# A change to a kernel

A Trainium2 kernel in Tile for eight cores. Each change is traced through the code before it is run; then its result is given, and at the end why.

## The inputs

From the reference program:

~~~python
D_MODEL = 2048
BATCH = 1
SEQ = 256
DEPTH = 1
CHUNK = 64
HEAD_DIM = 64
D_SSD = D_MODEL
D_RWKV = D_MODEL
D_MIX = D_SSD + D_RWKV
SSD_HEADS = D_SSD // HEAD_DIM
SSD_GROUPS = 4
SSD_HPG = SSD_HEADS // SSD_GROUPS
SSD_STATE = 128
CONV_WIDTH = 4
D_XBC = D_SSD + 2 * SSD_GROUPS * SSD_STATE
RWKV_HEADS = D_RWKV // HEAD_DIM
DECAY_LORA = 96
AAA_LORA = 96
GATE_LORA = 256
D_RWKV_IN = 3 * D_RWKV + DECAY_LORA + AAA_LORA + GATE_LORA
D_IN = D_SSD + D_XBC + SSD_HEADS + D_RWKV_IN
D_FF = -(-8 * D_MODEL // (3 * 256)) * 256
RMS_EPS = 1e-6
GATED_NORM_EPS = 1e-5
GN_EPS = 64e-5
kernel_name = "hymba_style_ssd_rwkv7_hybrid_block"
_first_inputs = setup_float32
_narrow_inputs = setup_float32
~~~

The reference program's inputs, by name, type and shape, before any split over the cores:

~~~text
x: bfloat16 [1, 256, 2048]
norm1_g: bfloat16 [1, 2048]
w_in: bfloat16 [1, 2048, 11744]
ssd_conv_w: bfloat16 [1, 4, 3072]
ssd_conv_b: bfloat16 [1, 3072]
ssd_dt_bias: bfloat16 [1, 32]
ssd_A_log: bfloat16 [1, 32]
ssd_D: bfloat16 [1, 32]
ssd_norm_g: bfloat16 [1, 2048]
rwkv_mu: bfloat16 [1, 6592]
rwkv_w0: bfloat16 [1, 2048]
rwkv_w2: bfloat16 [1, 96, 2048]
rwkv_a0: bfloat16 [1, 2048]
rwkv_a2: bfloat16 [1, 96, 2048]
rwkv_g2: bfloat16 [1, 256, 2048]
rwkv_k_k: bfloat16 [1, 2048]
rwkv_k_a: bfloat16 [1, 2048]
rwkv_r_k: bfloat16 [1, 2048]
rwkv_gn_w: bfloat16 [1, 2048]
rwkv_gn_b: bfloat16 [1, 2048]
w_out: bfloat16 [1, 4096, 2048]
norm2_g: bfloat16 [1, 2048]
w_gate: bfloat16 [1, 2048, 5632]
w_up: bfloat16 [1, 2048, 5632]
w_down: bfloat16 [1, 5632, 2048]
norm_f_g: bfloat16 [2048]
~~~

## The kernel

This version passes the check below. Parts that the changes do not touch are left out, as marked.

~~~python
import numpy as np
import ml_dtypes
import concourse.bass as bass
import concourse.tile as tile
from concourse import mybir
F32 = mybir.dt.float32
BF = mybir.dt.bfloat16
AF = mybir.ActivationFunctionType
OP = mybir.AluOpType
AX = mybir.AxisListType
GROUPS = [list(range(8))]
ALL8 = ("core_a", "core_b", "hbm")
D = 2048
O_Z, O_XS, O_B, O_C, O_DT = 0, 2048, 4096, 4608, 5120
O_R = 5152
O_K, O_V, O_L = O_R + 2048, O_R + 4096, O_R + 6144
DC = 0.6065306597126334
PR_G1, PR_MU, PR_MUL = 0, 8, 11
PR_W0, PR_A0, PR_KK, PR_KA, PR_RK, PR_CBX, PR_CWX, PR_CBB, PR_CWB, PR_SNG = 0, 1, 2, 3, 4, 5, 6, 10, 11, 15
def input_shard_spec():
    s8 = (None, ALL8)
    return {
        "ssd_dt_bias": s8, "ssd_A_log": s8, "ssd_D": s8, "ssd_norm_g": s8,
        "rwkv_w0": s8, "rwkv_a0": s8, "rwkv_k_k": s8, "rwkv_k_a": s8, "rwkv_r_k": s8,
        "rwkv_gn_w": s8, "rwkv_gn_b": s8,
        "rwkv_w2": (None, None, ALL8), "rwkv_a2": (None, None, ALL8), "rwkv_g2": (None, None, ALL8),
        "w_gate": (None, None, ALL8), "w_up": (None, None, ALL8), "w_down": (None, ALL8, None),
    }
# ... lines 29 to 31 left out
    def add(name, a):
        off[name] = (sum(c.shape[1] for c in cols), a.shape[1])
        cols.append(a.astype(np.float32))
# ... lines 35 to 51 left out
def kernel(tc, ins, outs):
    nc = tc.nc
    out = outs[0]
    V, S, G, T, SP = nc.vector, nc.scalar, nc.gpsimd, nc.tensor, nc.sync
# ... lines 56 to 65 left out
    with ExitStack() as es:
# ... lines 67 to 74 left out
        def psA(name, shape=(128, 512), dt=F32):
            return pA.tile(list(shape), dt, name=name, tag="a")
        def psB(name, shape=(128, 512), dt=F32):
            return pB.tile(list(shape), dt, name=name, tag="b")
        def st(name, shape, dt=BF):
            return wp.tile(list(shape), dt, name=name)
        def st0(name, shape, dt=BF):
            return p0.tile(list(shape), dt, name=name)
        def stt(tag, name, shape, dt=BF, bufs=2):
            return wp.tile(list(shape), dt, name=name, tag=tag, bufs=bufs)
        def wtile(name, shape, off, dt=BF):
            return wt.tile(list(shape), dt, name=name, offset=off)
        O_WL, O_X, O_XT = 49152, 49152 + 2304, 49152 + 2304 + 8192
        O_LOR, O_CS = O_XT + 8192, O_XT + 12288
        def after(a, b):
            tc.add_manual_dep(a.ins, b.ins.name, mybir.DependencyInfo(mybir.DependencyClass.Sync, mybir.DependencyReason.DATA), reason="pace")
        x = ins["x"]
        x_sb = wtile("x_sb", [128, 2, D], O_X)
        xT = wtile("xT", [128, 16, 256], O_XT)
# ... lines 94 to 104 left out
        S.dma_start(out=cst[:, 0:130], in_=c_dram[:, 0:130])
        S.dma_start(out=prow[PR_G1:PR_G1 + 8, :], in_=ins["norm1_g"][0, :].rearrange("(r c) -> r c", c=256))
        def C(name):
            o, n = coff[name]
            return cst[:, o:o + n]
        ident = C("ident")
        pid = SP.partition_id()
        grp = pid // 2
# ... lines 113 to 120 left out
        def wload(name, base):
            t = wtile(name, [128, 16, 256], len(wreg) * 8192)
            wreg[name] = t
            ds = []
            for q in range(2):
                ds.append(SP.dma_start(out=t[:, q * 8:(q + 1) * 8, :], in_=w_in[:, q * 8:(q + 1) * 8, bass.ds(pid * 256 + base, 256)]))
            return t, ds
        wK, _ = wload("wK", O_K)
        wR, _ = wload("wR", O_R)
        G.dma_start(out=small[64:68, 0:1], in_=ins["ssd_dt_bias"][0, :].unsqueeze(1))
        G.dma_start(out=small[64:68, 1:2], in_=ins["ssd_A_log"][0, :].unsqueeze(1))
        for r, n in ((PR_W0, "rwkv_w0"), (PR_A0, "rwkv_a0"), (PR_KK, "rwkv_k_k"), (PR_KA, "rwkv_k_a"), (PR_RK, "rwkv_r_k")):
            G.dma_start(out=prow2[r:r + 1, :], in_=ins[n][:, :])
# ... lines 134 to 150 left out
        V.memset(nh[:], -0.5)
        def rsqrt(dst, src, scale, eps, n, behind=None):
            ts = V.tensor_scalar(dst, src, scale, eps, op0=OP.mult, op1=OP.add)
            if behind is not None:
                after(ts, behind)
            return G.tensor_tensor(dst, dst, nh[:, 0:n], op=OP.pow)
# ... lines 157 to 160 left out
        u = x_sb
        xj = xT[:].rearrange("p a b -> p (a b)")
        HD = D // 2
        S.activation(xj[:, 0:HD], x_sb[:, 0, 0:HD], AF.Square, accum_out=ss[:, 0, 0:1])
        V.tensor_tensor_reduce(out=xj[:, HD:D], in0=x_sb[:, 0, HD:], in1=x_sb[:, 0, HD:], scale=1.0, scalar=0.0,
                               op0=OP.mult, op1=OP.add, accum_out=ss[:, 0, 1:2])
        S.activation(xj[:, D:2 * D], x_sb[:, 1, :], AF.Square, accum_out=ss[:, 1, 0:1])
        V.tensor_tensor(sc[:, 0:1], ss[:, 0, 0:1], ss[:, 0, 1:2], op=OP.add)
        pow0 = rsqrt(rs[:, 0:1], sc[:, 0:1], 1.0 / D, 1e-6, 1)
        def gset(dst, val):
            after(G.memset(dst, val), pow0)
        pcp = psB("pcp", [128, 2, 32], BF)
        for i in range(2):
            T.transpose(pcp[:, i, :], prow[:, i * 128:(i + 1) * 128], ident[0:32, 0:32])
        pca = st("pca", [128, 2, 32], F32)
        V.tensor_copy(pca[:], pcp[:])
        pda = st("pda", [128, 2, 4], F32)
        V.tensor_scalar(pda[:], pca[:, :, PR_MU:PR_MU + 4], -1.0, 1.0, op0=OP.mult, op1=OP.add)
        for tt in range(2):
            tps = []
            for hf in range(2):
                us_ = u[:, tt, hf * HD:(hf + 1) * HD], x_sb[:, tt, hf * HD:(hf + 1) * HD]
                if tt and hf:
                    S.activation(*us_, AF.Copy, scale=rs[:, tt:tt + 1])
                else:
                    ul = V.tensor_scalar(*us_, rs[:, tt:tt + 1], None, op0=OP.mult)
                tp = psA("tp", [128, 8, 128], BF)
                for k in range(8):
                    T.transpose(tp[:, k, :], u[:, tt, (hf * 8 + k) * 128:(hf * 8 + k + 1) * 128], ident)
                tps.append(tp)
            if tt == 0:
                rsqrt(rs[:, 1:2], ss[:, 1, 0:1], 1.0 / D, 1e-6, 1, ul)
            for hf in range(2):
                tp = tps[hf]
                for q in range(2):
                    r0 = PR_G1 + hf * 4
                    na = 0 if q == 0 or tt == 0 else 4
                    for k in range(na):
                        S.activation(xT[:, hf * 8 + 1 + 2 * k, tt * 128:(tt + 1) * 128], tp[:, 1 + 2 * k, :], AF.Copy, scale=pca[:, 1, r0 + k:r0 + k + 1])
                    if na < 4:
                        b0 = q + 2 * na
                        V.tensor_tensor(
                            xT[:, hf * 8 + b0:hf * 8 + 8:2, tt * 128:(tt + 1) * 128], tp[:, b0:8:2, :],
                            pca[:, q, r0 + na:r0 + 4].unsqueeze(2).to_broadcast([128, 4 - na, 128]), op=OP.mult)
        def proj(ps, w, c0, m=128, ks=range(16)):
            for k in ks:
                T.matmul(ps[0:m, :], w[:, k, c0:c0 + m], xT[:, k, :], start=(k == 0), stop=(k == 15))
        def shift_gen(name, w, row, r, pss=None):
            a = stt("sha", name + "_a", [128, 2, 256])
            b = stt("shb", name + "_b", [128, 2, 257])
            V.memset(b[:, :, 0:1], 0.0)
            for i in range(2):
                if pss:
                    ps = pss[i]
                else:
                    ps = psA(name + "ps", [128, 256])
                    proj(ps, w, i * 128, ks=range(8))
                    yield
                    proj(ps, w, i * 128, ks=range(8, 16))
                S.activation(a[:, i, :], ps[:], AF.Copy, scale=pda[:, i, row:row + 1])
                V.tensor_scalar(b[:, i, 1:257], ps[:], pca[:, i, PR_MU + row:PR_MU + row + 1], None, op0=OP.mult)
                V.tensor_tensor(r[:, i, :], a[:, i, :], b[:, i, 0:256], op=OP.add)
                yield
        psL = psA("psL", [128, 256])
        psK = [psA("k0ps", [128, 256]) for _ in range(2)]
        lk = ((psL, wL, 0, 68), (psK[0], wK, 0, 128), (psK[1], wK, 128, 128))
        for tt, b in ((0, 0), (0, 1), (1, 0), (0, 2), (1, 1), (1, 2)):
            ps, w, c0, m = lk[b]
            cols = slice(tt * 128, tt * 128 + 128)
            for k in range(16):
                T.matmul(ps[0:m, cols], w[:, k, c0:c0 + m], xT[:, k, cols], start=(k == 0), stop=(k == 15))
        lb = st("lb", [64, 257])
        V.memset(lb[:, 0:1], 0.0)
# ... lines 234 to 254 left out
        def P(i, r):
            return pc[:, i, r:r + 1]
        pcp = psB("pcp2", [128, 2, 32], BF)
        for i in range(2):
            tr = T.transpose(pcp[:, i, :], prow2[:, i * 128:(i + 1) * 128], ident[0:32, 0:32])
            if i == 0:
                after(tr, lo_done)
# ... lines 262 to 270 left out
        for tt in range(2):
# ... lines 272 to 277 left out
        for t in (tw, ad, sg):
            gset(t[64:128], 0.0)
        got_lora = S.activation(tw[0:64], lor[:, 5:7, :], AF.Tanh)
        V.tensor_copy(ad[0:64], lor[:, 4:6, :])
        late = []
        def ld(dst, src, paced=None):
            d = SP.dma_start(out=dst, in_=src)
            late.append(d)
            after(d, lo_done)
            return d
# ... lines 288 to 294 left out
        def rowb(name, src):
            t = st(name, [128, 256])
            ld(t[:], src.partition_broadcast(128))
            return t
        gnw = rowb("gnw", ins["rwkv_gn_w"][0, :])
        gnb = rowb("gnb", ins["rwkv_gn_b"][0, :])
        wZ, zd = wload("wZ", O_Z)
        Dr = st("Dr", [128, 4])
        ld(Dr[:], ins["ssd_D"][0, :].partition_broadcast(128))
# ... lines 304 to 315 left out
        def ldb(dst, src):
            d = SP.dma_start(out=dst, in_=src)
            after(d, big[-2])
            big.append(d)
        wO = st0("wO", [128, 4, D])
        wg = ins["w_gate"][0].rearrange("(k p) c -> p k c", p=128)
# ... lines 322 to 324 left out
        def load_gu(q, j, dep=None):
            w = (wg, wu)[j]
            t = wtile("wF%d%d" % (q, j), [128, 8, 704], (q * 2 + j) * 11264)
            wGU.append(t)
            for s in range(2):
                ldb(t[:, s * 4:s * 4 + 4, :], w[:, q * 8 + s * 4:q * 8 + s * 4 + 4, :])
                if dep is not None:
                    after(big[-1], dep)
        def load_down(dep):
            wD.extend(wtile("wD%d" % j, [128, D], O_XT + (j - 4) * 4096) for j in (4, 5))
            G.memset(wD[5][64:128, :], 0.0)
            for j in range(6):
                n = 128 if j < 5 else 64
                ldb(wD[j][0:n, :], ins["w_down"][0][j * 128:j * 128 + n, :])
                after(big[-1], dep)
# ... lines 340 to 342 left out
        next(gR)
        pcp = psB("pcp3", [128, 2, 32], BF)
        for i in range(2):
            tr = T.transpose(pcp[:, i, :], prow3[:, i * 128:(i + 1) * 128], ident[0:32, 0:32])
        V.tensor_copy(pc[:, :, 5:32], pcp[:, :, 5:32])
        V.tensor_scalar(hcb[:, :, 0:1], pc[:, :, PR_CBX:PR_CBX + 1], 0.5, None, op0=OP.mult)
        V.tensor_scalar(hcb[:, :, 1:2], pc[:, :, PR_CBB:PR_CBB + 1], 0.5, None, op0=OP.mult)
        dgs = {}
        def diagonals(cwr, i, eng):
            for j in range(4):
                dgs[cwr, i, j] = dg = stt("cvd", "cvd%d%d%d" % (cwr, i, j), [128, 128], bufs=9)
                eng.tensor_scalar(dg[:], ident, P(i, cwr + j), None, op0=OP.mult)
        thw = wtile("thw", [128, 2, 256], O_CS, F32)
        tha = st("tha", [128, 2, 256])
# ... lines 357 to 370 left out
        def halves(t, i):
            return t[:, i, :].rearrange("p (b c) -> p b c", b=2)
        for i in range(2):
            for j in range(2):
                T.matmul(pw[:, i, :], w2p[:, j, i * 128:(i + 1) * 128], tw[:, j, :], start=(j == 0), stop=(j == 1))
            S.activation(thw[:, i, :], pw[:, i, :], AF.Tanh, scale=0.5, bias=pd[:, i, 4:5])
            V.tensor_scalar(thw[:, i, :], thw[:, i, :], 0.5, 0.5, op0=OP.mult, op1=OP.add)
            V.tensor_tensor_scan(cs[:, i].rearrange("p b c -> p (b c)"), rst[:, 0:2, :].rearrange("p a b -> p (a b)"),
                                 thw[:, i, :], 0.0, op0=OP.mult, op1=OP.add)
        for i in range(2):
            for j in range(2):
                T.matmul(pa[:, i, :], a2p[:, j, i * 128:(i + 1) * 128], ad[:, j, :], start=(j == 0), stop=(j == 1))
            S.activation(tha[:, i, :], pa[:, i, :], AF.Tanh, scale=0.5, bias=pd[:, i, 5:6])
        for i in range(2):
            S.activation(Wc[:, i, :, 2:130], cs[:, i], AF.Exp, scale=-DC)
            V.scalar_tensor_tensor(bh[:, i, :], tha[:, i, :], 1.0, kkr[:, i, :], op0=OP.add, op1=OP.mult)
            S.activation(Wi[:, i], cs[:, i], AF.Exp, scale=DC)
            for e in range(2):
                sl = slice(e * 64, e * 64 + 64)
                V.tensor_tensor(arz[sl, 2 * i + e, :, 0, :], halves(kkr, i)[sl], Wc[sl, i, :, 1:129], op=OP.mult)
            V.scalar_tensor_tensor(halves(bh, i), halves(bh, i), -0.5, Wi[:, i], op0=OP.mult, op1=OP.mult)
        dcol_i = S.activation(dcol[:], cs[:, :, 0, 127], AF.Exp, scale=-DC)
        next(gR)
        next(gR, None)
        for r, i in ((PR_CWB, 0), (PR_CWX, 0), (PR_CWX, 1)):
            diagonals(r, i, G)
        def c4(t):
            return t[:].rearrange("p a (b c) -> p a b c", b=2)
        rk = st("rk", [128, 2, 256])
        def prep():
            for i in range(2):
                S.activation(kp[:, i, :], tha[:, i, :], AF.Identity, scale=pd[:, i, 6:7], bias=pd[:, i, 7:8])
            V.tensor_tensor(kp[:], kp[:], kk0[:], op=OP.mult)
            V.tensor_tensor(c4(kh), c4(kp), Wi[:], op=OP.mult)
            for e in range(2):
                sl = slice(e * 64, e * 64 + 64)
                V.tensor_tensor(arz[sl, e::2, :, 1, :], c4(rr)[sl], Wc[sl, :, :, 2:130], op=OP.mult)
            G.tensor_tensor(ar[:, :, 1, 0, :], c4(kkr)[:, :, 1], Wc[:, :, 1, 1:129], op=OP.mult)
            G.tensor_tensor(ar[:, :, 1, 1, :], c4(rr)[:, :, 1], Wc[:, :, 1, 2:130], op=OP.mult)
            after(S.activation(sg[0:64], lor[:, 0:4, :], AF.Tanh, scale=0.5), dcol_i)
        def bc4(name):
            return C(name).unsqueeze(1).to_broadcast([128, 4, 128])
        def ev(eng, dst, src):
            if eng is S:
                S.activation(dst, src, AF.Copy)
            else:
                V.tensor_copy(dst, src)
        Ak, Rk, Rb, P2, P2T, Mo2 = {}, {}, {}, {}, {}, {}
        def score(name, c, src, ar_):
            ps = psB(name, [128, 4, 128])
            for h in range(4):
                T.matmul(ps[:, h, :], src[:, h // 2, c * 128:c * 128 + 128], arz[:, h, c, ar_, :], start=True, stop=True)
            return ps
        def mm4(name, l, r):
            ps = psB(name, [128, 4, 128])
            for h in range(4):
                T.matmul(ps[:, h, :], l[:, h, :], r[:, h, :], start=True, stop=True)
            return ps
        def sb4(name):
            return stt("ch", name, [128, 4, 128], bufs=15)
        def mask_scores(slow, c, dst, ps, mask, scaled=False):
            if slow:
                for h in range(4):
                    if scaled:
                        S.activation(dst[:, h, :], ps[:, h, :], AF.Copy, scale=rn2[:, c, h:h + 1])
                if not scaled:
                    S.activation(dst[:], ps[:], AF.Copy)
                G.tensor_tensor(dst[:], dst[:], bc4(mask), op=OP.mult)
            elif scaled:
                for h in range(4):
                    V.scalar_tensor_tensor(dst[:, h, :], ps[:, h, :], rn2[:, c, h:h + 1], C(mask), op0=OP.mult, op1=OP.mult)
            else:
                V.tensor_tensor(dst[:], ps[:], bc4(mask), op=OP.mult)
        def rk_score(c, masked):
            pr_ = score("sR", c, kh, 1)
            Rk[c] = wtile("Rk%d" % c, [128, 4, 128], O_X + 5120 + c * 2048)
            masked(Rk[c], pr_, "u")
        def rb_score(c, masked):
            pb_ = score("sB", c, bh, 1)
            Rb[c] = st("Rb%d" % c, [128, 4, 128])
            masked(Rb[c], pb_, "u", True)
        def fast_masked(*a):
            mask_scores(False, 0, *a)
        def slow_masked(*a):
            mask_scores(True, 1, *a)
        def chain(c):
            slow = c == 1
            def copy(eng, dst, src):
                if slow or eng is S:
                    S.activation(dst, src, AF.Copy)
                else:
                    V.tensor_copy(dst, src)
            def masked(*a):
                mask_scores(slow, c, *a)
            def mm4add(name, l, r, q, dst):
                ps = psB(name, [128, 4, 128])
                for h in range(4):
                    T.matmul(ps[:, h, :], l[:, h, :], r[:, h, :], start=True, stop=not slow)
                    if slow:
                        T.matmul(ps[:, h, :], ident, q[:, h, :] if q else ident, start=False, stop=True)
                if slow:
                    S.activation(dst[:], ps[:], AF.Copy)
                else:
                    V.tensor_tensor(dst[:], ps[:], q[:] if q else bc4("ident"), op=OP.add)
            pm_ = score("sM", c, bh, 0)
            Mf = sb4("Mf%d" % c)
            for h in range(4):
                if h % 2 or slow:
                    S.activation(Mf[:, h, :], pm_[:, h, :], AF.Copy, scale=rn2[:, c, h:h + 1])
                else:
                    V.tensor_scalar(Mf[:, h, :], pm_[:, h, :], rn2[:, c, h:h + 1], None, op0=OP.mult)
# ... lines 482 to 486 left out
            masked(Ak[c], pk_, "su")
            pt_ = psB("sN", [128, 4, 128], BF)
            for h in range(4):
                T.transpose(pt_[:, h, :], M1[:, h, :], ident)
            N1 = sb4("Nd%d" % c)
            S.activation(N1[:], pt_[:], AF.Copy)
            (G if slow else V).tensor_tensor(Q1[:], M1[:], bc4("ident"), op=OP.add)
            Mo = []
            for lv, b in enumerate((16, 32, 64)):
                m = wtile("Mo%d_%d" % (c, lv), [128, 4, 128], O_WL + c * 1024) if lv == 0 else st("Mo%d_%d" % (c, lv), [128, 4, 128])
                gset(m[:], 0.0)
                for s0 in range(0, 128, 2 * b):
                    G.tensor_copy(m[s0:s0 + b, :, s0 + b:s0 + 2 * b], Mf[s0:s0 + b, :, s0 + b:s0 + 2 * b])
                Mo.append(m)
            Mo2[c] = Mo[2]
            yield
# ... lines 503 to 518 left out
            PT = sb4("PT0_%d" % c)
# ... lines 520 to 525 left out
            for lv in range(2):
                z = mm4("z1", Mo[lv], PT)
                ZT = sb4("ZT%d_%d" % (lv, c))
                copy(S, ZT[:], z[:])
                yield
                if lv == 0:
                    PTn = sb4("PT%d_%d" % (lv + 1, c))
                    mm4add("z3", Pc, ZT, PT, PTn)
                    PT = PTn
# ... lines 535 to 538 left out
            P2[c] = Pc
        def tokmajor(name, src, tt, scale=None):
            tp = psA(name + "p", [128, 4, 64], BF)
            for i in range(2):
                T.transpose(tp[:, 2 * i:2 * i + 2, :], src[:, i, tt * 128:(tt + 1) * 128], ident)
            d = st(name, [128, 4, 64])
            if scale is None:
                S.activation(d[:], tp[:], AF.Copy)
            else:
                V.tensor_tensor(d[:], tp[:], scale.unsqueeze(2).to_broadcast([128, 4, 64]), op=OP.mult)
            return d
        vt, kt, bt, A1, A2 = {}, {}, {}, {}, {}
        bon = st("bon", [128, 2, 4], F32)
        def rwkv_side():
# ... lines 553 to 558 left out
            yield
            pbn = psA("pbn", [128, 2, 4])
            for tt in range(2):
                for i in range(2):
# ... lines 563 to 567 left out
            for tt in range(2):
                pg = psA("pg", [128, 256])
                for j in range(4):
                    T.matmul(pg[:], sg[:, 3 - j, tt * 128:(tt + 1) * 128], g2p[:, j, :], start=(j == 0), stop=(j == 3))
                g_sb = st("g_sb%d" % tt, [128, 256])
                S.activation(g_sb[:], pg[:], AF.Copy)
                gsb[tt] = g_sb
                yield
        gsb = {}
        def gates():
            for tt in range(2):
                g_sb = gsb[tt]
                a1, a2 = st("a1_%d" % tt, [128, 256]), st("a2_%d" % tt, [128, 4, 64])
                after(G.tensor_tensor(a1[:], g_sb[:], gnw[:], op=OP.mult), conv_done[0])
                after(G.tensor_tensor(a2[:], vt[tt][:], bon[:, tt, :].unsqueeze(2).to_broadcast([128, 4, 64]), op=OP.mult), conv_done[0])
                a2f = a2[:].rearrange("p a b -> p (a b)")
                G.tensor_tensor(a2f, a2f, gnb[:], op=OP.add)
                G.tensor_tensor(a2f, a2f, g_sb[:], op=OP.mult)
                A1[tt], A2[tt] = a1, a2
# ... lines 587 to 590 left out
        def conv_proj(name, w, i, cwr, box):
            ps = psA(name + "ps", [128, 256])
            proj(ps, w, i * 128, ks=range(8))
            yield
            proj(ps, w, i * 128, ks=range(8, 16))
            e = stt("cve", name + "_e", [128, 260])
            V.memset(e[:, 0:4], 0.0)
            S.activation(e[:, 4:260], ps[:], AF.Copy)
            box.append((name, i, e, cwr))
            yield
        conv_done = []
        def conv_silu(box, hc, res):
            name, i, e, cwr = box.pop(0)
            pcv = psA(name + "cv", [128, 256])
            for j in range(4):
                T.matmul(pcv[:], dgs[cwr, i, j][:], e[:, 1 + j:257 + j], start=(j == 0), stop=(j == 3))
            th, hx = stt("cvt", name + "_t", [128, 256]), stt("cvh", name + "_h", [128, 256])
            S.activation(th[:], pcv[:], AF.Tanh, scale=0.5, bias=hcb[:, i, hc:hc + 1])
            S.activation(hx[:], pcv[:], AF.Identity, scale=0.5, bias=hcb[:, i, hc:hc + 1])
            yield
            o = st(name, [128, 256])
            conv_done[:] = [V.scalar_tensor_tensor(o[:], th[:], 1.0, hx[:], op0=OP.add, op1=OP.mult)]
            res.append(o)
        dtas = [st("dta", [128, 256])]
        def softplus():
# ... lines 616 to 623 left out
            G.tensor_copy(dtt[96:100, :], adt[64:68, :])
            dta = dtas[0]
            gset(dta[:], 0.0)
            G.tensor_copy(dta[64:68, :], adt[64:68, :])
            G.tensor_tensor(adt[64:68, :], adt[64:68, :], dta[64:68, :], op=OP.subtract)
            G.tensor_copy(dta[96:100, :], dta[64:68, :])
            G.tensor_copy(dta[64:68, :], adt[64:68, :])
            G.tensor_tensor(dta[32:36, :], adt[64:68, :], dta[64:68, :], op=OP.subtract)
        dcl = st("dcl", [128, 2, 2, 4], F32)
        def dt_columns():
            for tt in range(2):
                tp = psA("dtp", [128, 128])
                T.transpose(tp[:], dtt[:, tt * 128:(tt + 1) * 128], c32[:, 0:128])
                V.tensor_copy(dcl[:, tt, 0, :], tp[:, 64:68])
                V.tensor_scalar(dcl[:, tt, 1, :], tp[:, 96:100], -1.0, None, op0=OP.mult)
        def ssd():
            box = []
            yield from conv_proj("BC", wBC, 0, PR_CWB, box)
            bc = []
            xg = conv_proj("xs0", wX, 0, PR_CWX, box)
            next(xg)
            yield
            yield from conv_silu(box, 1, bc)
            mine = bc[0]
            bcr = wtile("bcr", [128, 8, 256], O_CS)
            with tc.collective(replica_groups=GROUPS, shared_outs=[bcr[:]], sems=1, stream="bc") as cc:
                (sem,) = cc.sems
                inc = cc.remote_dma_broadcast_einops(bcr[:], mine[:], remote_sem=sem, repeat="R p f -> S p R f")
                cc.wait_inc(sem, inc, acquire=[bcr[:]])
            BC = wtile("BC2", [128, 2, 256], O_LOR)
            bcl = SP.dma_start(out=BC[:], in_=bcr[:, bass.ds(grp * 2, 2), :])
            for j in range(4):
                o = (0, 128, 2048, 2176)[j]
                ldb(wO[:, j, :], ins["w_out"][0][bass.ds(pid * 256 + o, 128), :])
            Bc, Cc = BC[:, 0, :], BC[:, 1, :]
            yield
            yield from xg
            yield from conv_proj("xs1", wX, 1, PR_CWX, box)
            xs = []
            yield from conv_silu(box, 0, xs)
            yield
            yield from conv_silu(box, 0, xs)
            Dd = [st("Dd%d" % i, [128, 128]) for i in range(2)]
            for h in range(4):
                after(G.tensor_scalar(Dd[h // 2][:, (h % 2) * 64:(h % 2) * 64 + 64], ident[:, (h % 2) * 64:(h % 2) * 64 + 64], Dr[:, h:h + 1], None, op0=OP.mult), conv_done[0])
            CB = []
            for tt in range(2):
                n = 256 - tt * 128
                ps = psA("cbp", [128, n])
                T.matmul(ps[:], Bc[:, tt * 128:(tt + 1) * 128], Cc[:, tt * 128:256], start=True, stop=True)
                cbt = st("cb%d" % tt, [128, n])
                S.activation(cbt[:], ps[:], AF.Copy)
                CB.append(cbt)
            Ms = []
            dta = dtas[0]
            for tt in range(2):
                n = 256 - tt * 128
                m = st("ssm%d" % tt, [128, 4, n])
                for h in range(4):
                    ps = psA("lps", [128, n])
                    T.matmul(ps[:], C("sel%d" % h), dta[:, tt * 128:256], start=True, stop=False)
                    T.matmul(ps[:, 0:128], ident, C("neg"), start=False, stop=True)
                    S.activation(m[:, h, :], ps[:], AF.Exp, bias=dcl[:, tt, 1, h:h + 1])
                    if h == 1:
                        yield
                Ms.append(m)
                yield
            for tt in range(2):
                n = 256 - tt * 128
                V.tensor_tensor(Ms[tt][:], Ms[tt][:], CB[tt][:].unsqueeze(1).to_broadcast([128, 4, n]), op=OP.mult)
            yield
            zz = st("zz", [128, 2, 256])
            Xd = []
            for tt in range(2):
                ps = psA("zps", [128, 256])
                for k in range(8):
                    T.matmul(ps[:], xT[:, k, tt * 128:(tt + 1) * 128], wZ[:, k, :], start=(k == 0), stop=False)
                yield
                for k in range(8, 16):
                    T.matmul(ps[:], xT[:, k, tt * 128:(tt + 1) * 128], wZ[:, k, :], start=False, stop=(k == 15))
                yield
                th, hz = stt("cvt", "zt%d" % tt, [128, 256]), stt("cvh", "zh%d" % tt, [128, 256])
                S.activation(th[:], ps[:], AF.Tanh, scale=0.5)
                S.activation(hz[:], ps[:], AF.Copy, scale=0.5)
                tp = psA("xtp", [128, 4, 64], BF)
                for i in range(2):
                    T.transpose(tp[:, 2 * i:2 * i + 2, :], xs[i][:, tt * 128:(tt + 1) * 128], ident)
                yield
                V.scalar_tensor_tensor(zz[:, tt, :], th[:], 1.0, hz[:], op0=OP.add, op1=OP.mult)
                xd = st("xd%d" % tt, [128, 4, 64])
                V.tensor_tensor(xd[:], tp[:], dcl[:, tt, 0, :].unsqueeze(2).to_broadcast([128, 4, 64]), op=OP.mult)
                Xd.append(xd)
                yield
            load_gu(0, 0, bcl)
            load_gu(0, 1)
            load_gu(1, 0)
            sq = st("sq", [128, 2], F32)
            for lt in range(2):
                ps = psA("yps", [128, 4, 64])
                for i in range(2):
                    T.matmul(ps[:, 2 * i:2 * i + 2, :], xs[i][:, lt * 128:(lt + 1) * 128], Dd[i][:], start=True, stop=False)
                    for h in (2 * i, 2 * i + 1):
                        for tt in range(lt + 1):
                            o = (lt - tt) * 128
                            T.matmul(ps[:, h, :], Ms[tt][:, h, o:o + 128], Xd[tt][:, h, :], start=False, stop=(tt == lt and h == 2 * i + 1))
                V.tensor_tensor(yz[:, lt, :], ps[:].rearrange("p a b -> p (a b)"), zz[:, lt, :], op=OP.mult)
                S.activation(junk[:, 0:256], yz[:, lt, :], AF.Square, accum_out=sq[:, lt:lt + 1])
                yield
            sqr = st("sqr", [128, 8, 2], F32)
            with tc.collective(replica_groups=GROUPS, shared_outs=[sqr[:]], sems=1, stream="sq") as cc:
                (sem,) = cc.sems
                inc = cc.remote_dma_broadcast_einops(sqr[:], sq[:], remote_sem=sem, repeat="R p f -> S p R f")
                cc.wait_inc(sem, inc, acquire=[sqr[:]])
            yield
            sqm = st("sqm", [128, 2, 8], F32)
            got = V.tensor_tensor(sqm[:], sqr[:].rearrange("p r t -> p t r"), pmask[:].unsqueeze(1).to_broadcast([128, 2, 8]), op=OP.mult)
            V.tensor_reduce(srs[:], sqm[:], axis=AX.X, op=OP.add)
            rsqrt(srs[:], srs[:], 1.0, 1e-5, 2)
            load_gu(1, 1, got)
            yield
            for tt in range(2):
                V.tensor_scalar(yz[:, tt, :], yz[:, tt, :], srs[:, tt:tt + 1], None, op0=OP.mult)
            ssd_out(0)
            yield
            ssd_out(1)
            yield
        def to_yT(k0, src, tt):
            tp = psB("ytp", [128, 2, 128], BF)
            for i in range(2):
                T.transpose(tp[:, i, :], src[:, i * 128:(i + 1) * 128], ident)
            S.activation(yT[:, k0:k0 + 2, tt * 128:(tt + 1) * 128], tp[:], AF.Copy)
        def ssd_out(tt):
            tp = psB("ytp", [128, 2, 128], BF)
            for i in range(2):
                T.transpose(tp[:, i, :], yz[:, tt, i * 128:(i + 1) * 128], ident)
            for i in range(2):
                S.activation(yT[:, i, tt * 128:(tt + 1) * 128], tp[:, i, :], AF.Copy, scale=P(i, PR_SNG))
        Sb = st("Sb", [128, 2, 128])
        def mm4n(ps, l, r, start=True, stop=True):
            for h in range(4):
                T.matmul(ps[:, h, :], l[:, h, :], r[:, h, :], start=start, stop=stop)
        def chunk_out(c):
            ps = psB("rhs", [128, 4, 64])
            for i in range(2):
                if c:
                    T.matmul(ps[:, 2 * i:2 * i + 2, :], ar[:, i, c, 0, :], Sb[:, i, :], start=True, stop=False)
                for h in (2 * i, 2 * i + 1):
                    T.matmul(ps[:, h, :], Ak[c][:, h, :], vt[c][:, h, :], start=(c == 0), stop=(c == 0 or h == 2 * i + 1))
            rh = st("rh%d" % c, [128, 4, 64])
            S.activation(rh[:], ps[:], AF.Copy)
            yield
            w = st("w%d" % c, [128, 4, 64])
# ... lines 776 to 790 left out
            for i in range(2):
                if c:
                    T.matmul(py[:, 2 * i:2 * i + 2, :], ar[:, i, c, 1, :], Sb[:, i, :], start=True, stop=False)
                for h in (2 * i, 2 * i + 1):
                    T.matmul(py[:, h, :], Rk[c][:, h, :], vt[c][:, h, :], start=(c == 0), stop=False)
                    T.matmul(py[:, h, :], Rb[c][:, h, :], us[:, h, :], start=False, stop=(c == 0 or h == 2 * i + 1))
            yield
            mean = st("mean%d" % c, [128, 4], F32)
# ... lines 799 to 801 left out
            V.tensor_reduce(mean[:], py[:], axis=AX.X, op=OP.add)
            V.scalar_tensor_tensor(yc[:], mean[:].unsqueeze(2).to_broadcast([128, 4, 64]), -1.0 / 64, py[:], op0=OP.mult, op1=OP.add)
            V.tensor_tensor(y2[:], yc[:], yc[:], op=OP.mult)
            V.tensor_reduce(var[:], y2[:], axis=AX.X, op=OP.add)
# ... lines 806 to 808 left out
            if c == 0:
                pS = psB("pS", [128, 2, 128])
                for i in range(2):
                    hs = slice(2 * i, 2 * i + 2)
                    T.matmul(pS[:, i, :], kt[0][:, hs, :], vt[0][:, hs, :], start=True, stop=False)
                    T.matmul(pS[:, i, :], bt[0][:, hs, :], us[:, hs, :], start=False, stop=True)
            yield
            yo = w[:].rearrange("p a b -> p (a b)")
            V.tensor_tensor(yc[:], yc[:], var[:].unsqueeze(2).to_broadcast([128, 4, 64]), op=OP.mult)
            V.tensor_tensor(w[:], yc[:], A2[c][:], op=OP.add)
            to_yT(2, yo, c)
# ... lines 820 to 824 left out
        def run(*gens):
            for _ in gens[0]:
                for g in gens[1:]:
                    next(g, None)
        def drain(*gens):
            gens = list(gens)
            while gens:
                for g in list(gens):
                    if next(g, gens) is gens:
                        gens.remove(g)
        hres = st0("hres", [128, 2, 256], F32)
        def evac(dst, src, j):
            if j % 2:
                S.activation(dst, src, AF.Copy)
            else:
                V.tensor_copy(dst, src)
        def scatter(tag, piece, part, rec):
            for q in range(2):
                for j in (2 * q, 2 * q + 1):
                    piece(j, part[:, j * 512:(j + 1) * 512])
                    yield
                cols = slice(q * 1024, q * 1024 + 1024)
                with tc.collective(replica_groups=GROUPS, shared_outs=[rec[q][:]], sems=1, stream="rs%s%d" % (tag, q)) as cc:
                    (sem,) = cc.sems
                    inc = cc.remote_dma_broadcast_einops(rec[q][:], part[:, cols], remote_sem=sem, rearrange="R (S a) f -> S (R a) f")
                    cc.wait_inc(sem, inc, acquire=[rec[q][:]])
            yield
        def row_sum(rec, res):
            ps = psB("rps", [128, 256])
            res.append(ps)
            for cg in range(8):
                if cg == 4:
                    yield
                T.matmul(ps[:], C("E%d" % cg), rec[cg // 4][:, (cg % 4) * 256:(cg % 4 + 1) * 256], start=(cg == 0), stop=(cg == 7))
        def norm(tag, h, gain, v):
            q = st0("q" + tag, [128, 1], F32)
            S.activation(junk[:, 0:256], h, AF.Square, accum_out=q[:])
            yield
            ps = psB("nps", [128, 1])
            T.matmul(ps[:], c32[:, 128:256], q[:], start=True, stop=True)
            r = st0("r" + tag, [128, 1], F32)
            rsqrt(r[:], ps[:], 1.0, 1e-6, 1)
            V.scalar_tensor_tensor(v[:], h, r[:], gain, op0=OP.mult, op1=OP.mult)
            yield
        def outproj(a, pss=None):
            def piece(j, dst):
                ps = pss[j] if pss else psB("ops", [128, 512])
                if not pss:
                    for k in (2, 3, 0, 1):
                        outmm(a, ps, j, k)
                if j == 3:
                    V.tensor_copy(dst[:, 0:256], ps[:, 0:256])
                    S.activation(dst[:, 256:512], ps[:, 256:512], AF.Copy)
                else:
                    evac(dst, ps[:], j)
            return piece
        def outmm(a, ps, j, k):
            T.matmul(ps[:], yT[:, k, a * 128:(a + 1) * 128], wO[:, k, j * 512:(j + 1) * 512], start=(k == 2), stop=(k == 1))
        vT, rBs = {}, {}
        def ex(a, part, rec, ev_, pss=None):
            if a == 0:
                pT = psB("pT", [128, 2, 8, 16])
                for j in range(2):
                    T.matmul(pT[:, j].rearrange("p c i -> p i c"), xo[:, a, j * 128:(j + 1) * 128], ident, start=(j == 0), stop=False)
            yield from scatter("o%d" % a, outproj(a, pss), part, rec)
            if a == 0:
                for cg in range(8):
                    for j in range(2):
                        o = (cg % 4) * 256 + j * 128
                        T.matmul(pT[:, j, cg, :], rec[cg // 4][:, o:o + 128], C("E0")[:, 0::8], start=False, stop=(cg == 7 and j == 1))
                    if cg == 3:
                        yield
                src = pT[:]
            else:
                res = []
                yield from row_sum(rec, res)
                hb = st("hb%d" % a, [128, 256])
                V.tensor_tensor(hb[:], res[0][:], xo[:, a, :], op=OP.add)
                yield
                tp = psB("vtp", [128, 2, 128], BF)
                for j in range(2):
                    T.transpose(tp[:, j, :], hb[:, j * 128:(j + 1) * 128], ident)
                src = tp[:].rearrange("p j (i c) -> p j c i", c=8)
            mine = st("vm%d" % a, [128, 8, 2, 16])
            V.tensor_tensor(mine[:].rearrange("p c j i -> p j c i"), src, gT[:].unsqueeze(3).to_broadcast([128, 2, 8, 16]), op=OP.mult)
            with tc.collective(replica_groups=GROUPS, shared_outs=[ev_[:]], sems=1, stream="ag%d" % a) as cc:
                (sem,) = cc.sems
                inc = cc.remote_dma_broadcast_einops(ev_[:], mine[:].rearrange("p c j i -> p (c j i)"), remote_sem=sem, repeat="R p f -> S p R f")
                cc.wait_inc(sem, inc, acquire=[ev_[:]])
            vT[a] = ev_
            yield
            if a == 0:
                res = []
                for _ in row_sum(rec, res):
                    pass
            V.tensor_tensor(hres[:, a, :], res[0][:], xo[:, a, :], op=OP.add)
            q, r = st0("qn%d" % a, [128, 1], F32), st0("rn%d" % a, [128, 1], F32)
            S.activation(junk[:, 0:256], hres[:, a, :], AF.Square, accum_out=q[:])
            yield
            ps = psB("nps", [128, 1])
            T.matmul(ps[:], c32[:, 128:256], q[:], start=True, stop=True)
            rsqrt(r[:], ps[:], 1.0, 1e-6, 1)
            yield
            rd, rrow = st0("rd%d" % a, [128, 16], F32), st0("rrow%d" % a, [128, 16], F32)
            V.tensor_scalar(rd[:], C("mask16"), r[:], None, op0=OP.mult)
            ps = psB("rbp", [128, 16])
            T.matmul(ps[:], c32[:, 256:384], rd[:], start=True, stop=True)
            V.tensor_copy(rrow[:], ps[:])
            rB = st0("rB%d" % a, [128, 8, 16], F32)
            with tc.collective(replica_groups=GROUPS, shared_outs=[rB[:]], sems=1, stream="rb%d" % a) as cc:
                (sem,) = cc.sems
                inc = cc.remote_dma_broadcast_einops(rB[:], rrow[:], remote_sem=sem, repeat="R p f -> S p R f")
                cc.wait_inc(sem, inc, acquire=[rB[:]])
            rBs[a] = rB[:].rearrange("p r i -> p (r i)")
            yield
        got_rB = []
        def ffn(a, act):
            e = vT[a][:].rearrange("p r (k i) -> p r k i", i=16)
            V.memset(act[64:128, 5, :], 0.0)
            def gu(ps, which, j):
                for k in range(16):
                    T.matmul(ps[:], wGU[(k // 8) * 2 + which][:, k % 8, j * 128:(j + 1) * 128], e[:, :, k, :], start=(k == 0), stop=(k == 15))
            for j in range(5):
                pg = psA("fg", [128, 128])
                gu(pg, 0, j)
                yield
                pu = psA("fu", [128, 128])
                gu(pu, 1, j)
                yield
                rB = rBs[a]
                gr, gs = (p0.tile([128, 128], dt, name="%s%d_%d" % (t, a, j), tag=t, bufs=2) for t, dt in (("gr", F32), ("gs", BF)))
                got_rB.append(V.tensor_tensor(gr[:], pg[:], rB, op=OP.mult))
                S.activation(gs[:], gr[:], AF.Silu)
                ur = p0.tile([128, 128], F32, name="ur%d_%d" % (a, j), tag="ur", bufs=2)
                V.tensor_tensor(ur[:], pu[:], rB, op=OP.mult)
                V.tensor_tensor(act[:, j, :], gs[:], ur[:], op=OP.mult)
            pg = psA("fg", [128, 128])
            for k in range(16):
                T.matmul(pg[:], wE[:, k, :], e[:, :, k, :], start=(k == 0), stop=(k == 15))
            gr, gs, us_ = (p0.tile([n, 128], dt, name="%s%d_5" % (t, a), tag=t, bufs=2) for t, dt, n in (("gr", F32, 128), ("gs", BF, 64), ("ur", F32, 64)))
# ... lines 965 to 969 left out
        def down(a, act, part, rec):
            def piece(j, dst):
                ps = psA("dps", [128, 512])
                for k in range(6):
                    T.matmul(ps[:], act[:, k, :], wD[k][:, j * 512:(j + 1) * 512], start=(k == 0), stop=(k == 5))
                if j == 3:
                    V.tensor_copy(dst[:, 0:256], ps[:, 0:256])
                    S.activation(dst[:, 256:512], ps[:, 256:512], AF.Copy)
                else:
                    evac(dst, ps[:], j)
# ... lines 980 to 984 left out
            y = st("y%d" % a, [128, 256])
            yield from norm("f%d" % a, hf[:], nf, y)
            fin = st("fin%d" % a, [128, 8, 256])
            o = out[0, a * 128:(a + 1) * 128, :].rearrange("(r i) (cg c) -> (i cg) r c", i=16, cg=8)
            for q in range(2):
                rows = slice(q * 64, q * 64 + 64)
                with tc.collective(replica_groups=GROUPS, shared_outs=[fin[rows]], sems=1, stream="fin%d%d" % (a, q)) as cc:
                    (sem,) = cc.sems
                    inc = cc.remote_dma_broadcast_einops(fin[rows], y[rows], remote_sem=sem, repeat="R p f -> S p R f")
                    cc.wait_inc(sem, inc, acquire=[fin[rows]])
            yield
            SP.dma_start(out=o[0:64], in_=fin[0:64])
            S.dma_start(out=o[64:128], in_=fin[64:128])
        f, side, c0, c1 = ssd(), rwkv_side(), chain(0), chain(1)
        next(gV)
        next(gV)
        next(c0)
        prep()
        softplus()
        next(gV)
        next(gV, None)
        next(f)
        next(f)
        es.enter_context(tc.manual_schedule(engines={mybir.EngineType.PE, mybir.EngineType.DVE, mybir.EngineType.Activation}))
        def second():
            yield from c1
            yield from chunk_out(1)
        def step(g, n=1):
            for _ in range(n):
                next(g, None)
        o0, sec = chunk_out(0), second()
        gT = st0("gT", [128, 2, 8])
        def gains():
            pn2 = psB("pn2", [128, 512])
            T.matmul(pn2[:], C("cgsel"), nrow[:], start=True, stop=True)
            S.activation(n2f[:], pn2[:], AF.Copy)
            tp = psB("gtp", [128, 2, 8], BF)
            for j in range(2):
                T.transpose(tp[:, j, :], nrow[0:8, j * 128:(j + 1) * 128], ident[0:8, 0:8])
            V.tensor_copy(gT[:], tp[:])
        step(c0)
        dt_columns()
        step(f)
        step(c0)
        step(f)
        step(sec)
        step(side)
        step(f)
        step(c0)
        step(side)
        step(f)
        step(sec)
        step(c0)
        rk_score(0, fast_masked)
        gains()
        step(side)
        step(f)
        step(c0)
        step(f)
        step(f)
        step(c0)
        rk_score(1, slow_masked)
        step(side)
        step(f)
        step(c0)
        step(f)
        step(side)
        gates()
        step(sec)
        step(f)
        step(c0)
        step(f)
        rb_score(0, fast_masked)
        step(c0, 2)
        step(f)
        step(o0)
        step(f)
        step(o0)
        step(f)
        step(f)
        step(o0)
        step(f)
        step(f)
        step(o0)
        step(f)
        step(f)
        step(o0)
        rb_score(1, slow_masked)
        step(f)
        step(f)
        step(f)
        step(f, 3)
        step(o0)
        step(sec)
        step(o0)
        step(sec)
        step(f)
        step(o0)
        step(f)
        pss = [psA("ops", [128, 512]) for _ in range(4)]
        for j in range(4):
            for k in (2, 3):
                outmm(0, pss[j], j, k)
        for j in range(4):
            for k in (0, 1):
                outmm(0, pss[j], j, k)
        part0 = wtile("part0", [128, D], 45056)
        rec0 = [wtile("rec0_%d" % q, [128, 1024], O_LOR + q * 2048) for q in range(2)]
        ev0 = wtile("ev0", [128, 8, 256], O_CS)
        e0 = ex(0, part0, rec0, ev0, pss)
        step(e0, 5)
        step(sec)
        step(o0, 2)
        step(sec)
        step(f)
        step(sec, 3)
        step(e0, 3)
        step(sec)
        act0 = wtile("act0", [128, 6, 128], O_X + 4096)
        wE = wtile("wE", [128, 16, 128], O_X)
        for q in range(2):
            for j in range(2):
                G.tensor_copy(wE[:, q * 8:q * 8 + 8, j * 64:j * 64 + 64], wGU[q * 2 + j][:, :, 640:704])
        f0 = ffn(0, act0)
        step(f0)
        step(e0)
        step(f0)
        step(e0)
        step(f0)
        load_down(got_rB[0])
        for _ in sec:
            step(f0)
        mix_pool.__exit__(None, None, None)
        wp = es.enter_context(tc.sbuf_pool(name="late", bufs=1, reuse_waits="tile"))
        def bufs(tag):
            return st("part" + tag, [128, D]), [st("rec%s_%d" % (tag, q), [128, 1024]) for q in range(2)]
        ev1 = st("ev1", [128, 8, 256])
        e1 = ex(1, *bufs("o1"), ev1)
        act1 = st("act1", [128, 6, 128])
        step(e1, 4)
        for _ in f0:
            pass
        step(e1)
        d0 = down(0, act0, *bufs("d0"))
        step(d0)
        step(e1, 2)
        step(d0)
        step(e1)
        step(d0, 2)
        step(e1)
        f1 = ffn(1, act1)
        step(f1)
        step(d0)
        step(e1)
        step(f1)
        step(e1)
        for _ in f1:
            step(d0)
# ... lines 1143 to 1145 left out
~~~

## The check

Each version is built for the chip and then run in the instruction-level simulator with its race detector on. The run must end, and the outputs must be finite and agree with the reference within bounds. A version can fail by a data race, a semaphore race, a deadlock, NaN or inf, wrong values, a read of memory that it has not written, or a refusal by the build. The simulator fills memory that was never written with NaN and refuses most reads of bytes that still belong to an earlier tile. Tile gives a tile its slot at its first write; tiles of one tag take their slots in the order in which the code first writes them, while other ready work may be reordered; a deadlock over slots is found when the kernel is built. The race detector takes semaphore waits and drains, with what follows from them, as order. Queue order serves between TensorE's matmuls and transposes, except in the row-tile case below; on another engine it does not order a compute instruction's write after an earlier compute instruction's read, whatever the distance. It also counts as data races, when nothing orders them, two engines on one PSUM bank and 32-partition quadrant, reads included; two matmuls from different row tiles of one tiling mode into one bank and quadrant; and two Pool instructions in which different Q7 cores both read or both write the same 16 partitions, the cores being counted from each operand's start partition. A wait on an engine's compute instruction covers its earlier compute instructions. Most reads of SBUF or PSUM bytes last written under another tensor's name are refused, padding included.

## Change 1, to the kernel above

~~~diff
--- before.py
+++ after.py
@@ -666,6 +666,29 @@
             Dd = [st("Dd%d" % i, [128, 128]) for i in range(2)]
             for h in range(4):
                 after(G.tensor_scalar(Dd[h // 2][:, (h % 2) * 64:(h % 2) * 64 + 64], ident[:, (h % 2) * 64:(h % 2) * 64 + 64], Dr[:, h:h + 1], None, op0=OP.mult), conv_done[0])
+            yield
+            zz = st("zz", [128, 2, 256])
+            Xd = []
+            for tt in range(2):
+                ps = psA("zps", [128, 256])
+                for k in range(8):
+                    T.matmul(ps[:], xT[:, k, tt * 128:(tt + 1) * 128], wZ[:, k, :], start=(k == 0), stop=False)
+                yield
+                for k in range(8, 16):
+                    T.matmul(ps[:], xT[:, k, tt * 128:(tt + 1) * 128], wZ[:, k, :], start=False, stop=(k == 15))
+                yield
+                th, hz = stt("cvt", "zt%d" % tt, [128, 256]), stt("cvh", "zh%d" % tt, [128, 256])
+                S.activation(th[:], ps[:], AF.Tanh, scale=0.5)
+                S.activation(hz[:], ps[:], AF.Copy, scale=0.5)
+                tp = psA("xtp", [128, 4, 64], BF)
+                for i in range(2):
+                    T.transpose(tp[:, 2 * i:2 * i + 2, :], xs[i][:, tt * 128:(tt + 1) * 128], ident)
+                yield
+                V.scalar_tensor_tensor(zz[:, tt, :], th[:], 1.0, hz[:], op0=OP.add, op1=OP.mult)
+                xd = st("xd%d" % tt, [128, 4, 64])
+                V.tensor_tensor(xd[:], tp[:], dcl[:, tt, 0, :].unsqueeze(2).to_broadcast([128, 4, 64]), op=OP.mult)
+                Xd.append(xd)
+                yield
             CB = []
             for tt in range(2):
                 n = 256 - tt * 128
@@ -692,28 +715,6 @@
                 n = 256 - tt * 128
                 V.tensor_tensor(Ms[tt][:], Ms[tt][:], CB[tt][:].unsqueeze(1).to_broadcast([128, 4, n]), op=OP.mult)
             yield
-            zz = st("zz", [128, 2, 256])
-            Xd = []
-            for tt in range(2):
-                ps = psA("zps", [128, 256])
-                for k in range(8):
-                    T.matmul(ps[:], xT[:, k, tt * 128:(tt + 1) * 128], wZ[:, k, :], start=(k == 0), stop=False)
-                yield
-                for k in range(8, 16):
-                    T.matmul(ps[:], xT[:, k, tt * 128:(tt + 1) * 128], wZ[:, k, :], start=False, stop=(k == 15))
-                yield
-                th, hz = stt("cvt", "zt%d" % tt, [128, 256]), stt("cvh", "zh%d" % tt, [128, 256])
-                S.activation(th[:], ps[:], AF.Tanh, scale=0.5)
-                S.activation(hz[:], ps[:], AF.Copy, scale=0.5)
-                tp = psA("xtp", [128, 4, 64], BF)
-                for i in range(2):
-                    T.transpose(tp[:, 2 * i:2 * i + 2, :], xs[i][:, tt * 128:(tt + 1) * 128], ident)
-                yield
-                V.scalar_tensor_tensor(zz[:, tt, :], th[:], 1.0, hz[:], op0=OP.add, op1=OP.mult)
-                xd = st("xd%d" % tt, [128, 4, 64])
-                V.tensor_tensor(xd[:], tp[:], dcl[:, tt, 0, :].unsqueeze(2).to_broadcast([128, 4, 64]), op=OP.mult)
-                Xd.append(xd)
-                yield
             load_gu(0, 0, bcl)
             load_gu(0, 1)
             load_gu(1, 0)
@@ -1027,58 +1028,54 @@
         step(f)
         step(c0)
         step(f)
-        step(sec)
-        step(side)
         step(f)
         step(c0)
         step(side)
         step(f)
-        step(sec)
         step(c0)
         rk_score(0, fast_masked)
-        gains()
+        step(f)
+        step(c0)
         step(side)
         step(f)
         step(c0)
         step(f)
+        step(side)
         step(f)
         step(c0)
-        rk_score(1, slow_masked)
+        step(f)
         step(side)
         step(f)
         step(c0)
-        step(f)
         step(side)
         gates()
+        step(f)
+        step(c0, 2)
+        step(f)
+        step(o0)
+        rb_score(0, fast_masked)
+        step(f)
+        step(f)
+        step(o0)
+        step(f)
+        step(f)
+        step(o0)
+        step(f)
+        step(f)
+        step(o0)
+        step(f)
+        step(f)
+        step(f)
+        step(o0)
+        step(f, 3)
         step(sec)
-        step(f)
-        step(c0)
-        step(f)
-        rb_score(0, fast_masked)
-        step(c0, 2)
-        step(f)
-        step(o0)
-        step(f)
-        step(o0)
-        step(f)
-        step(f)
-        step(o0)
-        step(f)
-        step(f)
-        step(o0)
-        step(f)
-        step(f)
-        step(o0)
-        rb_score(1, slow_masked)
-        step(f)
-        step(f)
-        step(f)
-        step(f, 3)
         step(o0)
         step(sec)
         step(o0)
+        rk_score(1, slow_masked)
+        gains()
+        step(f)
         step(sec)
-        step(f)
         step(o0)
         step(f)
         pss = [psA("ops", [128, 512]) for _ in range(4)]
@@ -1094,6 +1091,7 @@
         e0 = ex(0, part0, rec0, ev0, pss)
         step(e0, 5)
         step(sec)
+        rb_score(1, slow_masked)
         step(o0, 2)
         step(sec)
         step(f)
~~~

### Trace

1. The diff, hunk by hunk.
 - Hunk 1 (ssd): adds a `yield` after the `Dd` loop and places the `zz`/`Xd` block there (psA `zps`, `xtp`; tags `cvt`, `cvh`; tiles `zz`, `xd0`, `xd1`).
 - Hunk 2 (ssd): removes that block from after the `Ms` multiply.
 - Hunk 3 (schedule): re-orders `step(f)`, `step(sec)`, `step(side)`, `step(c0)`, `step(o0)`; moves `gains()`, `rk_score(1, ...)`, `rb_score(0, ...)`; removes `rb_score(1, ...)` from its old place.
 - Hunk 4: puts `rb_score(1, slow_masked)` after `step(e0, 5)` and `step(sec)`.

2. Does the moved block read anything not yet made? It reads `xT`, `wZ`, `xs[0]`, `xs[1]` and `dcl`. Both `conv_silu(box, 0, xs)` calls precede it, and `dt_columns()` runs before the third `step(f)`. The operands exist, written under their own names.

3. Do its tiles clash with the later weight loads? `load_gu(0, 0, bcl)` still follows both the `zz` block and the `Ms` block. `part0` at 45056 to 49152 is still written after the `wZ` matmuls have been issued, and Tile tracks those dependencies. This closes.

4. How many yields does `ssd` have before and after? Old:
 - `conv_proj` BC gives 1, 2; the bare yield after `next(xg)` gives 3; `conv_silu` 4; after the `wO` loads 5; the rest of `xg` 6; `xs1` 7, 8; `conv_silu` 9; bare 10; `conv_silu` 11.
 - `Ms`: two per `tt`, 12 to 15; after the multiply 16.
 - `zz`: four per `tt`, 17 to 24.
 - `yps` 25, 26; after the `sq` collective 27; after `load_gu(1, 1, got)` 28; after `ssd_out(0)` 29; after `ssd_out(1)` 30.
 
 New: the extra yield is 12, `zz` 13 to 20, `Ms` 21 to 24, multiply 25, `yps` 26 and 27, `sq` collective 28, `load_gu(1, 1, got)` 29, `ssd_out(0)` 30, `ssd_out(1)` 31.

5. How many times is `f` advanced before `pss`? Old: two `next(f)`, then steps up to 29 at the `step(f)` just ahead of `pss`. That ends precisely at the yield after `ssd_out(0)`.
 New, by hand: two `next(f)`; 3 and 4 around the second `step(c0)`; 5, 6; 7 after `rk_score(0)`; 8, 9, 10; 11, 12; 13 after `gates()`; 14 after `step(c0, 2)`; 15, 16 after `rb_score(0)`; 17, 18; 19, 20; 21, 22, 23; `step(f, 3)` gives 26; 27 after `gains()`; the context `step(f)` before `pss` gives 28.

6. What has been issued at 28? The generator stands at the yield just after the `sq` collective. `V.tensor_tensor(sqm...)`, the scaling of `yz` and `ssd_out(0)` have not been traced. The extra yield needed one more step, and the list has one fewer: the shortfall is two.

7. Who then writes `yT[:, 0:2, 0:128]` before the read? The printed writers are `to_yT(2, yo, c)`, for k 2 and 3, and `ssd_out`, whose line is `S.activation(yT[:, i, tt * 128:(tt + 1) * 128], ...)`. The reader is `for k in (0, 1): outmm(0, pss[j], j, k)`, which takes `yT[:, k, 0:128]` as the stationary operand. It is traced before any write of k 0 or 1, so no dependency makes it wait, and PE is inside `manual_schedule`, so its order is as written.

8. Does a later step repair this? After `pss`, one `step(f)` follows (29, reaching `got` and `load_gu(1, 1, got)`). No further printed `step(f)` exists. Lines 1143 to 1145 are left out, but they come after both reads. `outproj(1)` would read the second half unwritten as well.

9. Remaining counts. `c0` gets ten scheduled advances in both versions, `side` five before `gates()`, `o0` eight before `pss`. `sec` gets three instead of five, and `for _ in sec` drains the rest. The insides of `chain` and `chunk_out` are partly left out, so their exact boundaries stay unjudged. `wGU[3]` exists by step 29, before the `wE` copies. `gT` and `n2f` are made before `e0`. No slot cycle shows in the printed lines.

10. Forecast: the first certain fault is TensorE reading `yT` columns for k 0 and 1 that nothing has written, which holds on every schedule. The simulator's memory there is NaN, so NaN in the sums is the next-likely report; an unseen clear of `yT` would give wrong values instead. A read of unwritten memory ranks first.

Verdict before the run: it reads memory that it has not written, or goes out of bounds (chance of passing: 4 in 100).

### Result

The version read memory that it had not written, or went out of bounds.

~~~text
concourse.bass_interp.WorkerFailure: Worker process crashed during simulation: 1 (exit code 1), 2 (exit code 1), 3 (exit code 1), 4 (exit code 1), 5 (exit code 1), 6 (exit code 1), 7 (exit code 1), 8 (exit code 1)
Worker 1 raised RuntimeError: Attempt to read data for sbuf tensor yT_553 (id: 91) accessed memory that's uninitialized
(The other workers' errors are in this exception's `raised`, and on stderr.)
~~~

## Trying a fix

Steps 6 to 8 of the trace found this fault. The message's `yT_553` (id 91) is the `yT` that `outmm(0, pss[j], j, k)` reads for k 0 and 1 at advance 28 of `f`; `ssd_out(0)` needs advance 30. The repair supplies the two missing advances.

~~~diff
--- before.py
+++ after.py
@@ -1068,5 +1068,5 @@
         step(f)
         step(o0)
-        step(f, 3)
+        step(f, 5)
         step(sec)
         step(o0)
~~~

Advance 28 then falls at `step(f, 5)`, 29 after `gains()`, and 30, with `ssd_out(0)`, just ahead of `pss`; the later `step(f)` makes 31 and traces `ssd_out(1)`. This restores the old stages of `f` around the last three `o0` steps before `pss`. What remains is the later chain 1: `rb_score(1, slow_masked)` and the longer `for _ in sec` loop may read placed tiles, declared in left-out lines, after `ev0`, `wE` or `act0` overwrote them. The count is certain; those placements make the chance moderate. Chance of passing: 70 in 100.

The patched version passed the check.

The run confirms the count: 30 advances before `pss`, 31 in all; the patched version was not run on a chip. It cures the fault and gives up none of the reordering. The forecast's worry that `rb_score(1, slow_masked)` reads "after `ev0`, `wE` or `act0` overwrote them" is false: in the code it precedes the writes of all three. The guess about tiles declared in left-out lines concerned a risk that did not show.

## Why change 1 failed

The deciding rule is the generator arithmetic in the code, together with the checker's refusal of uninitialized reads: a reader traced before its writer has no dependency to wait for. Before the change the count protected these lines: 29 advances, ending exactly after `ssd_out(0)`. A chip would be harmed too (not run): by the code the matmul would consume whatever SBUF bytes were there and never the SSD half.

The trace in hindsight. The forecast was right, by the true cause. Steps 4 to 7 decided it, and they hold on a recount. The result settles step 10's doubt: no unseen clear of `yT` covers the bytes read. Step 8's second fault, the unwritten second half for `outproj(1)`, is absent from the patched version, whose advance after `pss` is the 31st and runs `ssd_out(1)` before `e1`. Step 3 holds whichever slot `wZ` has, since its matmuls are traced before `load_gu(0, 0, bcl)` and before `part0` is written. Step 9 left the `chain` and `chunk_out` boundaries open because some of their lines are left out; that does not bear on the failure.

To carry over. When a generator-driven kernel gains or moves a `yield`, or its list of `step` calls is rewritten, count the advances needed to reach each producer and the advances given before each consumer outside the generator.
